# Output projection split into two contraction halves, the B-branch merge moved from Pool to the Vector engine, and the norm work moved one tile later

A Trainium2 kernel in raw Bass, reviewed for correctness before it was run.

## The reference

~~~python
import math
import jax, jax.numpy as jnp
from jax import lax
import numpy as np
D_MODEL = 1024
BATCH = 1
SEQ = 256
DEPTH = 2
HEAD_DIM = 64
MOBA_HEADS = 8
MOBA_WIDTH = MOBA_HEADS * HEAD_DIM
MOBA_BLOCK = 256
MOBA_TOPK = 3
MOBA_QCHUNK = 128
RWKV_HEADS = 8
RWKV_WIDTH = RWKV_HEADS * HEAD_DIM
DECAY_LORA = 64
ICLR_LORA = 64
GN_EPS = HEAD_DIM * 1e-5
DECAY_SCALE = math.exp(-0.5)
SWA_Q_HEADS = 8
SWA_KV_HEADS = 2
SWA_GROUP = SWA_Q_HEADS // SWA_KV_HEADS
SWA_WIDTH = SWA_Q_HEADS * HEAD_DIM
SWA_KV_WIDTH = SWA_KV_HEADS * HEAD_DIM
WINDOW = 128
SWA_BLOCK = 128
ROPE_THETA = 10000.0
LN_EPS = 1e-5
ALPHA = (2 * DEPTH) ** 0.25
BETA = (8 * DEPTH) ** -0.25
A_SPLITS = (MOBA_WIDTH, MOBA_WIDTH, MOBA_WIDTH, MOBA_WIDTH)
B_SPLITS = (RWKV_WIDTH, RWKV_WIDTH, RWKV_WIDTH, DECAY_LORA, ICLR_LORA, RWKV_WIDTH)
C_SPLITS = (SWA_WIDTH, SWA_KV_WIDTH, SWA_KV_WIDTH, SWA_WIDTH)
G_SPLITS = (D_MODEL, D_MODEL, D_MODEL)
GROUP_SPLITS = (sum(A_SPLITS), sum(B_SPLITS), sum(C_SPLITS), sum(G_SPLITS))
IN_WIDTH = sum(GROUP_SPLITS)
RWKV_IN_WIDTH = sum(B_SPLITS)
kernel_name = 'hybrid_moba_rwkv7_swa_sink_gated'
def _split(h, sizes):
    offs = np.cumsum(sizes)[:-1].tolist()
    return jnp.split(h, offs, axis=-1)
def layer_norm(x, g, b):
    xf = x.astype(jnp.float32)
    mu = xf.mean(-1, keepdims=True)
    var = jnp.square(xf - mu).mean(-1, keepdims=True)
    return ((xf - mu) * lax.rsqrt(var + LN_EPS) * g.astype(jnp.float32) + b.astype(jnp.float32)).astype(x.dtype)
def rope(x, positions):
    half = HEAD_DIM // 2
    inv = jnp.power(ROPE_THETA, -jnp.arange(half, dtype=jnp.float32) / half)
    ang = positions.astype(jnp.float32)[..., None] * inv
    cos = jnp.cos(ang)[:, :, None, :]
    sin = jnp.sin(ang)[:, :, None, :]
    xf = x.astype(jnp.float32)
    x1, x2 = xf[..., :half], xf[..., half:]
    return jnp.concatenate([x1 * cos - x2 * sin, x2 * cos + x1 * sin], axis=-1).astype(x.dtype)
def moba_attention(q, k, v):
    B, S, H, D = q.shape
    s_pad = -(-S // MOBA_BLOCK) * MOBA_BLOCK
    nb = s_pad // MOBA_BLOCK
    topk = min(MOBA_TOPK, nb)
    pad = ((0, 0), (0, s_pad - S), (0, 0), (0, 0))
    kb = jnp.pad(k, pad).reshape(B, nb, MOBA_BLOCK, H, D).transpose(0, 3, 1, 2, 4)
    vb = jnp.pad(v, pad).reshape(B, nb, MOBA_BLOCK, H, D).transpose(0, 3, 1, 2, 4)
    kmean = kb.astype(jnp.float32).mean(axis=3)
    qh = q.transpose(0, 2, 1, 3)
    bi = jnp.arange(B)[:, None, None, None]
    hi = jnp.arange(H)[None, :, None, None]
    blk_ids = jnp.arange(nb)
    offs = jnp.arange(MOBA_BLOCK)
    scale = D ** -0.5
    def chunk(c):
        q0 = c * MOBA_QCHUNK
        qc = lax.dynamic_slice_in_dim(qh, q0, MOBA_QCHUNK, axis=2)
        qpos = q0 + jnp.arange(MOBA_QCHUNK)
        own = q0 // MOBA_BLOCK
        gate = jnp.einsum('bhqd,bhnd->bhqn', qc.astype(jnp.float32), kmean)
        gate = jnp.where(blk_ids < own, gate, -jnp.inf)
        _, idx = lax.top_k(gate, topk)
        valid = idx < own
        ksel = kb[bi, hi, idx]
        vsel = vb[bi, hi, idx]
        s_sel = jnp.einsum('bhqd,bhqnkd->bhqnk', qc, ksel).astype(jnp.float32) * scale
        s_sel = jnp.where(valid[..., None], s_sel, -jnp.inf).reshape(B, H, MOBA_QCHUNK, topk * MOBA_BLOCK)
        kown = lax.dynamic_index_in_dim(kb, own, axis=2, keepdims=False)
        vown = lax.dynamic_index_in_dim(vb, own, axis=2, keepdims=False)
        s_own = jnp.einsum('bhqd,bhkd->bhqk', qc, kown).astype(jnp.float32) * scale
        kpos = own * MOBA_BLOCK + offs
        s_own = jnp.where(kpos[None, :] <= qpos[:, None], s_own, -jnp.inf)
        p = jax.nn.softmax(jnp.concatenate([s_sel, s_own], axis=-1), axis=-1).astype(v.dtype)
        p_sel = p[..., :topk * MOBA_BLOCK].reshape(B, H, MOBA_QCHUNK, topk, MOBA_BLOCK)
        p_own = p[..., topk * MOBA_BLOCK:]
        return (jnp.einsum('bhqnk,bhqnkd->bhqd', p_sel, vsel)
                + jnp.einsum('bhqk,bhkd->bhqd', p_own, vown))
    out = lax.map(chunk, jnp.arange(S // MOBA_QCHUNK))
    return out.transpose(1, 0, 3, 2, 4).reshape(B, S, H * D)
def swa_sink_attention(q, k, v, sinks):
    B, S, _, D = q.shape
    nb = S // SWA_BLOCK
    qb = q.reshape(B, nb, SWA_BLOCK, SWA_KV_HEADS, SWA_GROUP, D)
    pad = ((0, 0), (SWA_BLOCK, 0), (0, 0), (0, 0))
    kp = jnp.pad(k, pad).reshape(B, nb + 1, SWA_BLOCK, SWA_KV_HEADS, D)
    vp = jnp.pad(v, pad).reshape(B, nb + 1, SWA_BLOCK, SWA_KV_HEADS, D)
    kband = jnp.concatenate([kp[:, :-1], kp[:, 1:]], axis=2)
    vband = jnp.concatenate([vp[:, :-1], vp[:, 1:]], axis=2)
    s = jnp.einsum('bnqhgd,bnkhd->bnhgqk', qb, kband).astype(jnp.float32) * (D ** -0.5)
    qi = jnp.arange(SWA_BLOCK)[:, None]
    ki = jnp.arange(2 * SWA_BLOCK)[None, :] - SWA_BLOCK
    rel = qi - ki
    kabs = jnp.arange(nb)[:, None, None] * SWA_BLOCK + ki[None]
    mask = (rel >= 0)[None] & (rel < WINDOW)[None] & (kabs >= 0)
    s = jnp.where(mask[None, :, None, None], s, -jnp.inf)
    sink = sinks.astype(jnp.float32).reshape(SWA_KV_HEADS, SWA_GROUP)[None, None, :, :, None, None]
    m = jnp.maximum(s.max(-1, keepdims=True), sink)
    p = jnp.exp(s - m)
    denom = p.sum(-1, keepdims=True) + jnp.exp(sink - m)
    o = jnp.einsum('bnhgqk,bnkhd->bnqhgd', (p / denom).astype(v.dtype), vband)
    return o.reshape(B, S, SWA_Q_HEADS * D)
def rwkv7_time_mix(r, k, v, w_lo, a_lo, w0, w_up, a0, a_up, k_k, k_a, r_k, gn_g, gn_b):
    B, S, _ = r.shape
    H, D = RWKV_HEADS, HEAD_DIM
    f = lambda t: t.astype(jnp.float32)
    r, k, v, w_lo, a_lo = f(r), f(k), f(v), f(w_lo), f(a_lo)
    decay = jnp.exp(-DECAY_SCALE * jax.nn.sigmoid(f(w0) + jnp.tanh(w_lo) @ f(w_up)))
    a = jax.nn.sigmoid(f(a0) + a_lo @ f(a_up))
    kk = (k * f(k_k)).reshape(B, S, H, D)
    kk = kk / jnp.maximum(jnp.sqrt(jnp.sum(kk * kk, -1, keepdims=True)), 1e-12)
    k = k * (1.0 + (a - 1.0) * f(k_a))
    hd = lambda t: t.reshape(B, S, H, D)
    r4, k4, v4, w4, a4 = hd(r), hd(k), hd(v), hd(decay), hd(a)
    xs = tuple(jnp.moveaxis(t, 1, 0) for t in (r4, w4, k4, v4, kk, a4))
    def step(state, inp):
        r_t, w_t, k_t, v_t, kk_t, a_t = inp
        sa = jnp.einsum('bhvk,bhk->bhv', state, -kk_t)
        state = (state * w_t[:, :, None, :]
                 + sa[..., None] * (kk_t * a_t)[:, :, None, :]
                 + v_t[..., None] * k_t[:, :, None, :])
        return state, jnp.einsum('bhvk,bhk->bhv', state, r_t)
    state0 = jnp.zeros((B, H, D, D), jnp.float32)
    _, y = lax.scan(step, state0, xs)
    y = jnp.moveaxis(y, 0, 1)
    mu = y.mean(-1, keepdims=True)
    var = jnp.square(y - mu).mean(-1, keepdims=True)
    y = ((y - mu) * lax.rsqrt(var + GN_EPS)).reshape(B, S, H * D) * f(gn_g) + f(gn_b)
    bonus = (jnp.sum(r4 * k4 * f(r_k), -1, keepdims=True) * v4).reshape(B, S, H * D)
    return y + bonus
def hybrid_layer(x, positions, w_in, mu_rwkv, w0, w_up, a0, a_up, k_k, k_a, r_k,
                 gn_g, gn_b, sinks, w_branch_a, w_branch_b, w_branch_c, w_out, ln_g, ln_b):
    B, S, _ = x.shape
    h = x @ w_in
    hA, hB, hC, hG = _split(h, GROUP_SPLITS)
    qa, ka, va, za = _split(hA, A_SPLITS)
    qa = rope(qa.reshape(B, S, MOBA_HEADS, HEAD_DIM), positions)
    ka = rope(ka.reshape(B, S, MOBA_HEADS, HEAD_DIM), positions)
    oa = moba_attention(qa, ka, va.reshape(B, S, MOBA_HEADS, HEAD_DIM))
    hB_prev = jnp.pad(hB, ((0, 0), (1, 0), (0, 0)))[:, :S]
    hB = hB + (hB_prev - hB) * mu_rwkv
    rb, kb, vb, wlo, alo, zb = _split(hB, B_SPLITS)
    ob = rwkv7_time_mix(rb, kb, vb, wlo, alo, w0, w_up, a0, a_up, k_k, k_a, r_k, gn_g, gn_b).astype(x.dtype)
    qc, kc, vc, zc = _split(hC, C_SPLITS)
    qc = rope(qc.reshape(B, S, SWA_Q_HEADS, HEAD_DIM), positions)
    kc = rope(kc.reshape(B, S, SWA_KV_HEADS, HEAD_DIM), positions)
    oc = swa_sink_attention(qc, kc, vc.reshape(B, S, SWA_KV_HEADS, HEAD_DIM), sinks)
    ga, gb, gc = _split(hG, G_SPLITS)
    ya = (oa * jax.nn.silu(za)) @ w_branch_a
    yb = (ob * jax.nn.silu(zb)) @ w_branch_b
    yc = (oc * jax.nn.silu(zc)) @ w_branch_c
    merged = jax.nn.sigmoid(ga) * ya + jax.nn.sigmoid(gb) * yb + jax.nn.sigmoid(gc) * yc
    out = merged @ w_out
    return layer_norm(ALPHA * x + out, ln_g, ln_b)
def setup_inputs(seed: int = 0) -> dict:
    key = jax.random.key(seed)
    ks = jax.random.split(key, 24)
    L = DEPTH
    nrm = lambda k, shape, s: jax.random.normal(k, shape, jnp.float32) * s
    x = jax.random.normal(ks[0], (BATCH, SEQ, D_MODEL), jnp.float32)
    positions = jnp.broadcast_to(jnp.arange(SEQ, dtype=jnp.int32)[None, :], (BATCH, SEQ))
    return {
        'x': x,
        'positions': positions,
        'w_in': nrm(ks[1], (L, D_MODEL, IN_WIDTH), D_MODEL ** -0.5),
        'mu_rwkv': jax.random.uniform(ks[2], (L, RWKV_IN_WIDTH), jnp.float32),
        'w0': nrm(ks[3], (L, RWKV_WIDTH), 1.0),
        'w_up': nrm(ks[4], (L, DECAY_LORA, RWKV_WIDTH), 0.5 * DECAY_LORA ** -0.5),
        'a0': nrm(ks[5], (L, RWKV_WIDTH), 0.5),
        'a_up': nrm(ks[6], (L, ICLR_LORA, RWKV_WIDTH), 0.5 * ICLR_LORA ** -0.5),
        'k_k': 0.85 + nrm(ks[7], (L, RWKV_WIDTH), 0.05),
        'k_a': 1.0 + nrm(ks[8], (L, RWKV_WIDTH), 0.05),
        'r_k': nrm(ks[9], (L, RWKV_HEADS, HEAD_DIM), 0.1),
        'gn_g': 1.0 + nrm(ks[10], (L, RWKV_WIDTH), 0.05),
        'gn_b': nrm(ks[11], (L, RWKV_WIDTH), 0.01),
        'sinks': nrm(ks[12], (L, SWA_Q_HEADS), 1.0),
        'w_branch_a': nrm(ks[13], (L, MOBA_WIDTH, D_MODEL), BETA * MOBA_WIDTH ** -0.5),
        'w_branch_b': nrm(ks[14], (L, RWKV_WIDTH, D_MODEL), BETA * RWKV_WIDTH ** -0.5),
        'w_branch_c': nrm(ks[15], (L, SWA_WIDTH, D_MODEL), BETA * SWA_WIDTH ** -0.5),
        'w_out': nrm(ks[16], (L, D_MODEL, D_MODEL), BETA * D_MODEL ** -0.5),
        'ln_g': 1.0 + nrm(ks[17], (L, D_MODEL), 0.05),
        'ln_b': nrm(ks[18], (L, D_MODEL), 0.01),
    }
def reference(x, positions, w_in, mu_rwkv, w0, w_up, a0, a_up, k_k, k_a, r_k,
              gn_g, gn_b, sinks, w_branch_a, w_branch_b, w_branch_c, w_out, ln_g, ln_b):
    for l in range(DEPTH):
        x = hybrid_layer(x, positions, w_in[l], mu_rwkv[l], w0[l], w_up[l], a0[l], a_up[l],
                         k_k[l], k_a[l], r_k[l], gn_g[l], gn_b[l], sinks[l],
                         w_branch_a[l], w_branch_b[l], w_branch_c[l], w_out[l], ln_g[l], ln_b[l])
    return x
_drawn_inputs = setup_inputs
def setup_inputs(seed=0):
    import zlib
    import numpy as np
    out = dict(_drawn_inputs(seed))
    spreads = {}
    factors = {'w_up': 8.0,
     'a0': 3.396,
     'a_up': 4.314,
     'k_k': 58.789,
     'k_a': 8.0,
     'r_k': 3.877,
     'gn_g': 8.0,
     'gn_b': 64.0,
     'sinks': 8.0,
     'w_branch_a': 3.217,
     'w_branch_c': 3.332,
     'ln_b': 4.082}
    for name, (base, spread) in spreads.items():
        noise = np.random.default_rng([zlib.crc32(name.encode()), seed]).standard_normal(out[name].shape)
        drawn = base * np.exp(spread * noise) if base else spread * noise
        out[name] = __import__('jax').numpy.asarray(drawn.astype(out[name].dtype))
    for name, factor in factors.items():
        out[name] = (out[name] * factor).astype(out[name].dtype)
    return out
~~~

## The kernel before

This version passed the check below.

Parts that the change does not touch are left out, as marked.

~~~python
import math
from contextlib import ExitStack
import numpy as np
import concourse.bass as bass
from concourse import mybir
P = 128
D = 1024
SEQ = 256
DEPTH = 2
HD = 64
H = 8
W5 = 512
KT = D // P
ALPHA = (2 * DEPTH) ** 0.25
DECAY_SCALE = math.exp(-0.5)
GN_EPS = HD * 1e-5
LN_EPS = 1e-5
SCALE = HD ** -0.5
CH = 64
NC = SEQ // CH
NVEC = 17 + 28
RAW, SPL = 4, 4
ROUND = 1.5 * 2.0 ** 23
TWO_PI = (6.28125, 0.0019350051879882812, 2 * math.pi - 6.28125 - 0.0019350051879882812)
PI_MAX = 3.1415925
INPUTS = ("x", "positions", "w_in", "mu_rwkv", "w0", "w_up", "a0", "a_up", "k_k", "k_a", "r_k", "gn_g", "gn_b", "sinks",
          "w_branch_a", "w_branch_b", "w_branch_c", "w_out", "ln_g", "ln_b", "consts")
LEAD = 3
C_ID, C_BO, C_CEN = 0, 128, 256
C_MSK = 384
C_M16, C_M32 = 512, 576
C_RST = 640
C_INV = C_RST + SEQ
C_SEL2 = C_INV + 32
C_SEL8 = C_SEL2 + 2
C_EYE16 = C_SEL8 + 512
C_NEG = C_EYE16 + 256
C_ALL = C_NEG + 256
UNITS = [
    ("lora", "T", "w_in", 3584, 128, 8), ("r", "T", "w_in", 2048, W5, 8), ("k", "T", "w_in", 2560, W5, 8),
    ("v", "T", "w_in", 3072, W5, 8), ("Aq", "N", "w_in", 0, W5, 8), ("Ak", "N", "w_in", 512, W5, 8),
    ("Av", "N", "w_in", 1024, W5, 8), ("Cq", "N", "w_in", 4224, W5, 8), ("Ckv", "N", "w_in", 4736, 256, 8),
    ("zA", "T", "w_in", 1536, W5, 8), ("GA0", "N", "w_in", 5504, W5, 8), ("GA1", "N", "w_in", 6016, W5, 8),
    ("bA0", "N", "w_branch_a", 0, W5, 4), ("bA1", "N", "w_branch_a", 512, W5, 4),
    ("zC", "T", "w_in", 4992, W5, 8), ("GC0", "N", "w_in", 7552, W5, 8), ("GC1", "N", "w_in", 8064, W5, 8),
    ("bC0", "N", "w_branch_c", 0, W5, 4), ("bC1", "N", "w_branch_c", 512, W5, 4),
    ("zB", "T", "w_in", 3712, W5, 8), ("GB0", "N", "w_in", 6528, W5, 8), ("GB1", "N", "w_in", 7040, W5, 8),
    ("bB0", "N", "w_branch_b", 0, W5, 4), ("bB1", "N", "w_branch_b", 512, W5, 4),
    ("o0", "N", "w_out", 0, W5, 8), ("o1", "N", "w_out", 512, W5, 8),
]
UIDX = {u[0]: i for i, u in enumerate(UNITS)}
TILES = []
for _u, (_n, _lay, _src, _c, _w, _k) in enumerate(UNITS):
    _step = {128: 4, 256: 4, W5: 2}[_w]
    TILES += [(_u, _k0, _step) for _k0 in range(0, _k, _step)]
NT = len(TILES)
assert NT % RAW == 0 and NT % SPL == 0 and len(UNITS) % 2 == 0
LAST = {u: max(n for n, t in enumerate(TILES) if t[0] == u) for u in range(len(UNITS))}
def _attn(x, g0):
    out = []
    for g in range(6):
        out += [(g0 + 2 * g, "sc", x, g), (g0 + 2 * g + 2, "pt", x, g), (g0 + 2 * g + 3, "pv", x, g)]
    return out + [(g0 + 7, "ot", x, 0), (g0 + 15, "ot", x, 1)]
MIXED = ("lora", "r", "k", "v", "zB")
WORK = [(-1, "xt", t, h) for t in range(2) for h in range(2)] + [(-1, "vec")]
WORK += [(3, "dec", i) for i in range(2)] + [(3, "icl", i) for i in range(2)]
WORK += [(10, "nss", "k"), (12, "nrt", "k"), (13, "nrb", "k", 0), (13, "nrb", "k", 1)]
WORK += [(14, "vt", 0), (14, "vt", 1)]
WORK += [(19, "qt", "Aq", 0), (19, "qt", "Aq", 1), (23, "qt", "Ak", 0), (23, "qt", "Ak", 1)]
WORK += _attn("A", 24) + [(22, "bon", 0), (22, "bon", 1)]
WORK += [(23 + i, "rs", i // 4, (i % 4) // 2, i % 2) for i in range(8)]
WORK += [(36, "qt", "Cq", 0), (36, "qt", "Cq", 1), (37, "qt", "Ck", 0), (37, "qt", "Ck", 1)] + _attn("C", 38)
for _i, (_c, _t) in enumerate([(c, t) for c in range(2) for t in range(2)]):
    WORK += [(41 + _i // 2, "w1", _c, _t), (44 + _i // 2, "t1", _c, _t), (46 + _i // 2, "tt1", _c, _t),
             (48 + _i // 2, "w2", _c, _t), (51 + _i // 2, "tt2", _c, _t)]
WORK += [(53, "bt", "b", 0), (53, "bt", "b", 1), (54, "bt", "k", 0), (54, "bt", "k", 1)]
for _c in range(NC):
    WORK += [(54 + 3 * _c, "cp", _c), (55 + 3 * _c, "cu", _c), (56 + 3 * _c, "cy", _c)]
    WORK += [(56 + 3 * _c, "cs", _c)] if _c < NC - 1 else []
WORK += [(67, "cen", 0), (67, "cen", 1), (68, "nss", "y"), (70, "nrt", "y"), (71, "nrb", "y", 0), (71, "nrb", "y", 1)]
WORK += [(79, "mt", t, h) for t in range(2) for h in range(2)]
WORK = [w for _, w in sorted(enumerate(WORK), key=lambda e: (e[1][0], e[0]))]
GAP = {w[1:]: w[0] for w in WORK}
WIDX = {w[1:]: i for i, w in enumerate(WORK)}
def release(w):
    kind = w[0]
    renamed = {"xt": "xtl", "mt": "mtl", "sc": "exp"}
    on_act = ("vec", "dec", "icl", "nrt", "vt", "qt", "sc", "pt", "ot", "w1", "w2", "bt", "cp", "cy", "cen")
    return ("act" if kind in on_act else "dve", (renamed.get(kind, kind),) + w[1:])
def unit_release(name):
    if name in MIXED:
        return "dve", ("shift", name)
    if name in ("Aq", "Ak", "Cq"):
        return "dve", ("rope", name, 1)
    if name == "Ckv":
        return "dve", ("ropek", 1)
    if name == "Av":
        return "act", ("Av",)
    if name[0] == "z":
        return "dve", ("sz", name[1])
    if name[0] == "G":
        return "act", ("gate", name)
    return "dve", ("bmul" if name[0] == "b" else "res", name)
G_STEP = {"A": 41, "C": 55, "B": 74}
def _order(eng):
# ... lines 106 to 113 left out
    for n in range(NT + 1):
# ... lines 115 to 129 left out
            else:
                out += [(n, "shift", name)] if name in MIXED else []
                out += [(n, "rope", name, t) for t in range(2)] if name in ("Aq", "Ak", "Cq") else []
                out += [(n, "ropek", t) for t in range(2)] if name == "Ckv" else []
                out += [(n, "sz", name[1])] if name in ("zA", "zC") else []
                out += [(n, "bmul", name)] if name[0] == "b" else []
                out += [(n, "res", name)] if name[0] == "o" else []
        for w in WORK:
            if w[0] == n - 1 and n > 0:
                if w[1] == "sc":
                    out += [(n, "exp" if eng == "act" else "max") + w[2:]]
                elif w[1] == "mt":
                    out += [(n, "mth" if eng == "act" else "mtl") + w[2:]]
                elif release(w[1:])[0] == eng:
                    out += [(n,) + w[1:]]
        if eng == "act":
            out += [(n, "en"), (n, "ex"), (n, "ei"), (n, "ec")] if n == 8 else []
            out += [(n, "ghi", x) for x in "ACB" if G_STEP[x] == n]
        else:
            out += {5: [(n, "ld"), (n, "scan")], 9: [(n, "ta")], 15: [(n, "k2")], 16: [(n, "ara")], 17: [(n, "kb")]}.get(n, [])
            out += [(n, "sub", n - 35)] if 35 <= n < 38 else []
            out += [(n, "gn")] if n == 72 else []
            for x in "ACB":
                out += [(n, "g", x), (n, "glo", x)] if G_STEP[x] == n else []
    if eng == "dve":
        out += [(NT, "stats"), (NT, "norm", 0), (NT, "norm", 1)]
    return out
PE_ORDER = [w for w in WORK if w[0] == -1]
for _n in range(NT):
    PE_ORDER += [(_n, "tile", _n)] + [w for w in WORK if w[0] == _n]
ACT_ORDER, DVE_ORDER = _order("act"), _order("dve")
POOL_ORDER = [(0, k) for k in ("zero", "cx", "rnk", "arr", "rk", "kt", "lm1", "lm2", "states", "addC0", "addC1", "rny", "addB0", "addB1", "rstd")]
ORDER = dict(pe=PE_ORDER, act=ACT_ORDER, dve=DVE_ORDER, pool=POOL_ORDER)
PER = {e: len(o) for e, o in ORDER.items()}
NUM = {e: {w[1:]: i + 1 for i, w in enumerate(o)} for e, o in ORDER.items()}
LINKS = dict(dve=88, pool=1)
def constants():
    c = np.zeros((P, C_ALL), np.float32)
    i = np.arange(P)
    c[:, C_ID:C_ID + P] = np.eye(P)
    same = (i[:, None] // HD) == (i[None, :] // HD)
    c[:, C_BO:C_BO + P] = same
    c[:, C_CEN:C_CEN + P] = np.eye(P) - same / HD
    s, t = (i % CH)[:, None], np.arange(CH)[None, :]
    c[:, C_MSK:C_MSK + CH] = s < t
    c[:, C_MSK + CH:C_MSK + 2 * CH] = s <= t
    c[:, C_M16:C_M16 + CH] = (s // 32 == t // 32) & (s // 16 != t // 16)
    c[:, C_M32:C_M32 + CH] = s // 32 != t // 32
    c[:, C_RST:C_RST + SEQ] = (np.arange(SEQ) % CH != 0)
    half = HD // 2
    c[:, C_INV:C_INV + half] = np.power(np.float32(10000.0), -np.arange(half, dtype=np.float32) / half)
    c[:, C_SEL2] = i < HD
    c[:, C_SEL2 + 1] = i >= HD
    for j in range(4):
        for h in range(2):
            c[2 * j + h, C_SEL8 + j * P + h * HD:C_SEL8 + j * P + (h + 1) * HD] = 1
    c[:, C_EYE16:C_EYE16 + 256] = np.eye(16).reshape(-1)
# ... lines 187 to 190 left out
def hybrid_trunk(nc, x, positions, w_in, mu_rwkv, w0, w_up, a0, a_up, k_k, k_a, r_k, gn_g, gn_b, sinks,
                 w_branch_a, w_branch_b, w_branch_c, w_out, ln_g, ln_b, consts, out):
    f32, f32r, bf16, i32 = mybir.dt.float32, mybir.dt.float32r, mybir.dt.bfloat16, mybir.dt.int32
    ACT, ALU, AX = mybir.ActivationFunctionType, mybir.AluOpType, mybir.AxisListType
    weights = dict(w_in=w_in, w_branch_a=w_branch_a, w_branch_b=w_branch_b, w_branch_c=w_branch_c, w_out=w_out)
    blocks = nc.dram_tensor("blocks", (P, 256), f32, kind="Internal").ap()
    inverses = nc.dram_tensor("inverses", (P, 512), f32, kind="Internal").ap()
    with ExitStack() as ctx:
        def sb(name, cols, dt=f32, rows=P):
            return ctx.enter_context(nc.sbuf_tensor(name, [rows, cols], dt))
# ... lines 201 to 219 left out
        S = [None, q_tr[:, 0:512], q_tr[:, 512:1024], k_tr[:, 0:512]]
# ... lines 221 to 231 left out
        pb = [ctx.enter_context(nc.psum_tensor(f"pb{i}", [P, W5], f32)) for i in range(4)]
        wb = [ctx.enter_context(nc.psum_tensor(f"wb{i}", [P, W5], f32)) for i in range(4)]
        def sem(name):
            return ctx.enter_context(nc.semaphore(name))
# ... lines 236 to 244 left out
        MUROW = {"lora": 12, "r": 0, "k": 4, "v": 8, "zB": 13}
        TDST = {"lora": lora, "r": r_t, "k": k_t, "v": v_t, "zB": k_t}
# ... lines 247 to 278 left out
        def linker(name, l):
            n = [0]
            def link():
                n[0] += 1
                return l * LINKS[name] + n[0]
# ... lines 284 to 286 left out
        def _(sp):
# ... lines 288 to 292 left out
            for l in range(DEPTH):
# ... lines 294 to 299 left out
                if l:
                    sp.wait_ge(dve_done, at("dve", "gn", back=True))
                sp.dma_start(vrow[0:17, :], mu_rwkv[ly, :].rearrange("a (r c) -> (a r) c", c=P)).then_inc(vec_in, 16)
                for i, v in ((0, w0), (1, a0), (2, k_k), (3, k_a), (5, gn_g), (6, gn_b)):
# ... lines 304 to 308 left out
                for n, (u, k0, kn) in enumerate(TILES):
# ... lines 310 to 319 left out
                    if n == 45:
                        sp.wait_ge(dve_done, at("dve", "sub", 2))
                        sp.dma_start(inverses[:, :], tmp[:, 256:768]).then_inc(t_out, 16)
                    if n == 46:
                        sp.wait_ge(t_out, l * 16 + 16)
                        sp.wait_ge(pool_done, at("pool", "zero"))
                        for i, dst in enumerate((T, TT)):
                            for blk in range(8):
# ... lines 328 to 346 left out
        def _(pe):
# ... lines 348 to 351 left out
            for l in range(DEPTH):
                at = counter(l)
                def fill(w):
# ... lines 355 to 380 left out
                    elif kind == "nss":
                        src = b_t if a[0] == "k" else ysq
                        pe.wait_ge(act_done, at("act", *(("ksq",) if a[0] == "k" else ("cen", 1))))
                        for t in range(2):
                            for j in range(4):
                                last = mm(b[:, t * 8 + 2 * j:t * 8 + 2 * j + 2], jt(src, j, t), cst[:, C_SEL2:C_SEL2 + 2], start=True, stop=True)
                    elif kind == "nrt":
                        pe.wait_ge(pool_done, at("pool", "rn" + a[0]))
                        for t in range(2):
                            last = tr(b[0:8, t * P:(t + 1) * P], rn[:, t * 8:(t + 1) * 8], ident)
                    elif kind == "nrb":
                        pe.wait_ge(act_done, at("act", "nrt", a[0]))
                        for q in range(2):
                            j = 2 * a[1] + q
# ... lines 395 to 403 left out
                    elif kind == "bon":
                        pe.wait_ge(pool_done, at("pool", "rk"))
                        for q in range(2):
                            j = 2 * a[0] + q
# ... lines 408 to 451 left out
                    elif kind == "rs":
                        t, par, half = a
                        pe.wait_ge(pool_done, at("pool", "kt"))
                        pe.wait_ge(dve_done, at("dve", "kb"))
                        p0 = 64 * par
# ... lines 457 to 463 left out
                    elif kind in ("w1", "w2", "t1", "tt1", "tt2"):
# ... lines 465 to 467 left out
                        if kind == "w1":
                            pe.wait_ge(t_in, l * 256 + 256)
                            pe.wait_ge(pool_done, at("pool", "lm1"))
                        elif kind == "w2":
                            pe.wait_ge(pool_done, at("pool", "lm2"))
                            pe.wait_ge(dve_done, at("dve", "t1", 1, 1))
                        elif kind == "tt2":
# ... lines 475 to 502 left out
                        for j in range(4):
                            o = slice(t * W5 + j * P, t * W5 + (j + 1) * P)
                            mm(b[:, j * P:(j + 1) * P], btok[r, o], uch[r, o], start=True, stop=False)
                            last = mm(b[:, j * P:(j + 1) * P], ktok[r, o], vtok[r, o], start=False, stop=True)
                    elif kind == "cy":
                        c, t, r = a[0], a[0] // 2, rows(a[0])
                        pe.wait_ge(dve_done, at("dve", "cu", c))
                        if c > 0:
                            for j in range(4):
                                mm(b[:, j * CH:(j + 1) * CH], S[c][:, j * P:(j + 1) * P],
                                   ar[:, (j * NC + c) * 128 + 64:(j * NC + c + 1) * 128], start=(j == 0), stop=False, skip_group_check=True)
                        for h in range(8):
                            vc = slice(t * W5 + h * HD, t * W5 + (h + 1) * HD)
                            o = b[64 * (h % 2):64 * (h % 2) + 64, (h // 2) * CH:(h // 2 + 1) * CH]
                            mm(o, uch[r, vc], scm[r, sco(h, t, 1)], start=(c == 0 and h < 2), stop=False, skip_group_check=True)
                            last = mm(o, vtok[r, vc], scm[r, sco(h, t, 3)], start=False, stop=(h >= 6), skip_group_check=True)
                    elif kind == "cen":
                        pe.wait_ge(act_done, at("act", "cy", NC - 1))
                        last = mm(b[:, :], centre, yt[:, a[0] * 512:(a[0] + 1) * 512], start=True, stop=True)
                    elif kind == "mt":
                        t, h = a
                        pe.wait_ge(pool_done, at("pool", "addB1"))
                        for q in range(4):
                            last = tr(b[:, q * P:(q + 1) * P], merged[:, t * D + (4 * h + q) * P:t * D + (4 * h + q + 1) * P], ident)
                    last.then_inc(pe_done, 1)
                def project(n):
                    u, k0, kn = TILES[n]
                    name, lay, _, _, width, _ = UNITS[u]
                    first, final = k0 == 0, n == LAST[u]
                    pe.wait_ge(act_done, at("act", "hi", n))
                    pe.wait_ge(dve_done, at("dve", "lo", n))
                    if first:
                        e, m = unit_release(UNITS[(u - 2) % len(UNITS)][0])
                        if l or not u < 2:
                            pe.wait_ge(done[e], at(e, *m, back=u < 2))
                        if name == "lora":
                            pe.wait_ge(act_done, at("act", "xth", 1, 1))
                            pe.wait_ge(dve_done, at("dve", "xtl", 1, 1))
                        elif name == "o0":
                            pe.wait_ge(act_done, at("act", "mth", 1, 1))
                            pe.wait_ge(dve_done, at("dve", "mtl", 1, 1))
                        elif name[0] == "b":
                            pe.wait_ge(act_done, at("act", "ghi", name[1]))
                            pe.wait_ge(dve_done, at("dve", "glo", name[1]))
                    ahi, alo = (g_hi, g_lo) if name[0] == "b" else (xt_hi, xt_lo)
                    hi, lo = w_hi[:, slot(n)], w_lo[:, slot(n)]
                    if lay == "T":
                        for kk in range(kn):
                            ah, al = jt(ahi, k0 + kk), jt(alo, k0 + kk)
                            for j in range(width // P):
                                o = pbank(name, j // 2)[:, (j % 2) * SEQ:(j % 2 + 1) * SEQ]
                                cs = slice(kk * width + j * P, kk * width + (j + 1) * P)
                                mm(o, hi[:, cs], ah, start=(first and kk == 0 and j % 2 == 0), stop=False, skip_group_check=True)
                                mm(o, hi[:, cs], al, start=False, stop=False, skip_group_check=True)
                                last = mm(o, lo[:, cs], ah, start=False, stop=(final and kk == kn - 1), skip_group_check=True)
                    else:
                        for t in range(2):
                            o = pbank(name, t)[:, 0:width]
                            for kk in range(kn):
                                cs = slice(kk * width, (kk + 1) * width)
                                ah, al = jt(ahi, k0 + kk, t), jt(alo, k0 + kk, t)
                                mm(o, ah, hi[:, cs], start=(first and kk == 0), stop=False)
                                mm(o, ah, lo[:, cs], start=False, stop=False)
                                last = mm(o, al, hi[:, cs], start=False, stop=(final and kk == kn - 1))
                    last.then_inc(pe_done, 1)
                for _, *m in PE_ORDER:
# ... lines 569 to 573 left out
        def _(act):
            A = nc.scalar.activation
# ... lines 576 to 587 left out
            for l in range(DEPTH):
                at = counter(l)
                def run(kind, *a):
# ... lines 591 to 629 left out
                    if kind == "ex":
                        act.wait_ge(pool_done, at("pool", "cx"))
                        return A(ld, ld, ACT.Exp).then_inc(act_done, 1)
                    if kind == "ei":
# ... lines 634 to 694 left out
                    if kind == "ztanh":
                        name = "z" + a[0]
                        act.wait_ge(pe_done, at("pe", "tile", LAST[UIDX[name]]))
                        if a[0] == "A":
                            act.wait_ge(dve_done, at("dve", "kb"))
                            act.wait_ge(pool_done, at("pool", "kt"))
                        else:
                            act.wait_ge(dve_done, at("dve", "glo", {"C": "A", "B": "C"}[a[0]]))
# ... lines 703 to 707 left out
                    if kind == "gate":
# ... lines 709 to 712 left out
                        else:
                            act.wait_ge(dve_done, at("dve", "bmul", "b" + {"C": "A", "B": "C"}[name[1]] + name[2]))
                        for t in range(2):
                            last = A(gate[:, t * D + c * 512:t * D + (c + 1) * 512], pbank(name, t)[:, :], ACT.Tanh, scale=0.5)
# ... lines 717 to 728 left out
        def _(dve):
# ... lines 730 to 754 left out
            for l in range(DEPTH):
                at = counter(l)
                link, links = linker("dve", l)
                def run(kind, *a):
# ... lines 759 to 818 left out
                    if kind == "k2":
                        dve.wait_ge(dve_done, at("dve", "nrb", "k", 1))
                        return stt(k_t[:, :], tmp[:, :], 1.0, k_t[:, :], ALU.add, ALU.mult).then_inc(dve_done, 1)
                    if kind == "ara":
                        dve.wait_ge(act_done, at("act", "ex"))
# ... lines 824 to 826 left out
                    if kind == "kb":
                        tt(b_t[:, :], b_t[:, :], iclr, ALU.mult).then_inc(dve_chain, 1)
                        dve.wait_ge(dve_chain, link())
                        dve.wait_ge(act_done, at("act", "en"))
                        return tt(b_t[:, :], b_t[:, :], en[:, :], ALU.mult).then_inc(dve_done, 1)
# ... lines 832 to 835 left out
                    if kind in ("rope", "ropek"):
# ... lines 837 to 855 left out
                        tt(sw, src.rearrange("p (n two d) -> p n two d", two=2, d=32)[:, :, ::-1, :], sin2, ALU.mult).then_inc(dve_chain, 1)
                        dve.wait_ge(dve_chain, link())
                        last = tt(o, o, rswap[:, 0:n * HD].rearrange("p (n d) -> p n d", d=HD), ALU.add)
                        if kind == "ropek":
                            last.then_inc(dve_chain, 1)
                            dve.wait_ge(dve_chain, link())
                            last = nc.vector.tensor_copy(kd[:, :, 1, :], kd[:, :, 0, :])
                        return last.then_inc(dve_done, 1)
                    if kind == "max":
# ... lines 865 to 872 left out
                        nc.vector.reduce_max(mx[:, o4:o4 + n], wbank("sc", *a)[:, :].rearrange("p (n k) -> p n k", n=n), AX.X).then_inc(dve_chain, 1)
                        dve.wait_ge(dve_chain, link())
                        if x_ == "A":
                            return ts(nb[:, o4:o4 + n], mx[:, o4:o4 + n], -SCALE, None, ALU.mult).then_inc(dve_done, 1)
# ... lines 877 to 879 left out
                        stt(nb[:, o4:o4 + n], mx[:, o4:o4 + n], -SCALE, nsink[:, sk], ALU.mult, ALU.min).then_inc(dve_chain, 1)
                        dve.wait_ge(dve_chain, link())
                        return tt(esk[:, o4:o4 + n], sink[:, sk], nb[:, o4:o4 + n], ALU.add).then_inc(dve_done, 1)
                    if kind == "pv":
                        x_, g = a
# ... lines 885 to 887 left out
                        if x_ == "C":
                            tt(den[:, o4:o4 + n], den[:, o4:o4 + n], esk[:, o4:o4 + n], ALU.add).then_inc(dve_chain, 1)
                            dve.wait_ge(dve_chain, link())
                        nc.vector.reciprocal(rec[:, o4:o4 + n], den[:, o4:o4 + n]).then_inc(dve_chain, 1)
                        dve.wait_ge(dve_chain, link())
                        if g >= 2:
                            dve.wait_ge(act_done, at("act", "ot", x_, 0))
# ... lines 895 to 904 left out
                    if kind == "sub":
                        if a[0] == 0:
                            dve.wait_ge(lb_in, l * 16 + 16)
                            nc.vector.tensor_copy(X, cst[:, C_EYE16:C_EYE16 + 256]).then_inc(dve_chain, 1)
                            dve.wait_ge(dve_chain, link())
                        else:
                            dve.wait_ge(dve_done, at("dve", "sub", a[0] - 1))
                        x3, l3 = X.rearrange("p (t c) -> p t c", c=16), lb.rearrange("p (s t) -> p s t", t=16)
                        for s in range(5 * a[0], 5 * a[0] + 5):
                            n, c = 15 - s, s + 1
                            pr = subt[:, 0:n * c].rearrange("p (t c) -> p t c", c=c)
                            tt(pr, l3[:, s, s + 1:16].unsqueeze(2).to_broadcast([P, n, c]),
                                    x3[:, s, 0:c].unsqueeze(1).to_broadcast([P, n, c]), ALU.mult).then_inc(dve_chain, 1)
                            dve.wait_ge(dve_chain, link())
                            last = tt(x3[:, s + 1:16, 0:c], x3[:, s + 1:16, 0:c], pr, ALU.add)
                            if s < 5 * a[0] + 4:
                                last.then_inc(dve_chain, 1)
                                dve.wait_ge(dve_chain, link())
                        if a[0] == 2:
                            last.then_inc(dve_chain, 1)
                            dve.wait_ge(dve_chain, link())
                            last = nc.vector.tensor_copy(XT.rearrange("p (c t) -> p c t", t=16), X.rearrange("p (t c) -> p c t", c=16))
                        return last.then_inc(dve_done, 1)
                    if kind in ("t1", "tt1", "tt2"):
                        dst = T if kind == "t1" else TT
                        o = dst[rows(a[0]), a[1] * 512:(a[1] + 1) * 512]
                        return tt(o, o, b[rows(a[0]), :], ALU.add).then_inc(dve_done, 1)
                    if kind == "cu":
                        c = a[0]
                        return nc.vector.tensor_copy(uch[rows(c), (c // 2) * W5:(c // 2 + 1) * W5], b[rows(c), :]).then_inc(dve_done, 1)
                    if kind == "cs":
                        c = a[0]
                        dve.wait_ge(pool_done, at("pool", "states"))
                        for p_ in range(2):
                            r = slice(64 * p_, 64 * p_ + 64)
# ... lines 940 to 943 left out
                            else:
                                tt(blk(S[c + 1]), blk(b), blk(S[c]), ALU.add).then_inc(dve_chain, 1)
                                dve.wait_ge(dve_chain, link())
                                last = tt(blk(S[c + 1]), blk(S[c + 1]), e, ALU.mult)
                        return last.then_inc(dve_done, 1)
                    if kind == "gn":
                        dve.wait_ge(dve_done, at("dve", "nrb", "y", 1))
                        for j in range(4):
                            last = ts(jt(b_t, j), jt(b_t, j), vec(GG, j), vec(GB, j), ALU.mult, ALU.add)
                        last.then_inc(dve_chain, 1)
                        dve.wait_ge(dve_chain, link())
                        return tt(v_t[:, :], v_t[:, :], b_t[:, :], ALU.add).then_inc(dve_done, 1)
                    if kind == "sz":
                        dve.wait_ge(act_done, at("act", "ztanh", a[0]))
                        for t in range(2):
                            o = sz[:, t * 512:(t + 1) * 512]
                            last = stt(o, o, 1.0, z_part(a[0], t), ALU.add, ALU.mult)
                        return last.then_inc(dve_done, 1)
                    if kind == "g":
                        dve.wait_ge(dve_done, at("dve", "sz", a[0]))
                        if a[0] == "B":
                            dve.wait_ge(dve_done, at("dve", "gn"))
                        else:
                            dve.wait_ge(act_done, at("act", "ot", a[0], 1))
                        return stt(sz[:, :], {"A": o_A, "C": o_C, "B": v_t}[a[0]][:, :], 0.5, sz[:, :], ALU.mult, ALU.mult).then_inc(dve_done, 1)
                    if kind == "glo":
                        dve.wait_ge(act_done, at("act", "ghi", a[0]))
                        return tt(g_lo[:, :], sz[:, :], g_hi[:, :].bitcast(f32), ALU.subtract).then_inc(dve_done, 1)
                    if kind == "bmul":
                        name, c = a[0], int(a[0][2])
                        dve.wait_ge(pe_done, at("pe", "tile", LAST[UIDX[name]]))
                        dve.wait_ge(act_done, at("act", "gate", "G" + name[1:]))
                        if name[1] != "A" and name != "bC0":
                            dve.wait_ge(pool_done, at("pool", "add" + {"bC1": "C0", "bB0": "C1", "bB1": "B0"}[name]))
                        for t in range(2):
                            cols = slice(t * D + c * 512, t * D + (c + 1) * 512)
                            o = merged[:, cols] if name[1] == "A" else tmp[:, t * 512:(t + 1) * 512]
                            last = stt(o, gate[:, cols], 1.0, pbank(name, t)[:, :], ALU.add, ALU.mult)
                        return last.then_inc(dve_done, 1)
                    if kind == "res":
                        name, c = a[0], int(a[0][1])
                        dve.wait_ge(pe_done, at("pe", "tile", LAST[UIDX[name]]))
                        for t in range(2):
                            o = xres[:, t * D + c * 512:t * D + (c + 1) * 512]
                            last = stt(o, o, ALPHA, pbank(name, t)[:, :], ALU.mult, ALU.add)
                        return last.then_inc(dve_done, 1)
                    if kind == "stats":
                        dve.wait_ge(dve_done, at("dve", "res", "o1"))
                        for i in range(4):
                            last = nc.vector.bn_stats(stat[:, i * 6:(i + 1) * 6], xres[:, i * 512:(i + 1) * 512])
                        last.then_inc(dve_chain, 1)
                        dve.wait_ge(dve_chain, link())
                        for t in range(2):
                            last = nc.vector.bn_aggr(agg[:, 2 * t:2 * t + 2], stat[:, t * 12:(t + 1) * 12])
                        last.then_inc(dve_chain, 1)
                        dve.wait_ge(dve_chain, link())
                        return ts(rstd[:, :], agg[:, :].rearrange("p (t two) -> p t two", two=2)[:, :, 1], LN_EPS, None, ALU.add).then_inc(dve_done, 1)
                    if kind == "norm":
                        t = a[0]
                        dve.wait_ge(pool_done, at("pool", "rstd"))
                        dve.wait_ge(ln_in, l * 32 + 32)
                        o = xres[:, t * D:(t + 1) * D]
                        ts(o, o, agg[:, 2 * t:2 * t + 1], rstd[:, t:t + 1], ALU.subtract, ALU.mult).then_inc(dve_chain, 1)
                        dve.wait_ge(dve_chain, link())
                        tt(o, o, lnp[:, 0:D], ALU.mult).then_inc(dve_chain, 1)
                        dve.wait_ge(dve_chain, link())
                        return tt(o, o, lnp[:, D:2 * D], ALU.add).then_inc(dve_done, 1)
                    raise ValueError(kind)
                for i, (_, *m) in enumerate(DVE_ORDER):
# ... lines 1013 to 1017 left out
        def _(pool):
            tt = nc.gpsimd.tensor_tensor
            pool.wait_ge(angles_ready, 1)
            for l in range(DEPTH):
                at = counter(l)
                link, links = linker("pool", l)
                def run(kind):
                    if kind == "zero":
                        if l:
                            pool.wait_ge(dve_done, at("dve", "norm", 1, back=True))
                        nc.gpsimd.memset(T[:, :], 0.0).then_inc(pool_chain, 1)
                        pool.wait_ge(pool_chain, link())
                        return nc.gpsimd.memset(TT[:, :], 0.0).then_inc(pool_done, 1)
                    if kind == "cx":
                        pool.wait_ge(dve_done, at("dve", "scan"))
                        return tt(ld, cum, ld, ALU.subtract).then_inc(pool_done, 1)
                    if kind in ("rnk", "rny"):
                        pool.wait_ge(dve_done, at("dve", "nss", kind[2]))
                        return tt(rn[:, :], ss[:, :], mhalf[:, :], ALU.pow).then_inc(pool_done, 1)
                    if kind == "arr":
                        pool.wait_ge(act_done, at("act", "ei"))
                        pool.wait_ge(dve_done, at("dve", "shift", "r"))
                        o = ar[:, :].rearrange("p (n two t) -> p n two t", two=2, t=CH)[:, :, 1, :]
                        return tt(o, r_t.rearrange("p (n t) -> p n t", t=CH), cum.rearrange("p (n t) -> p n t", t=CH), ALU.mult).then_inc(pool_done, 1)
                    if kind == "rk":
                        pool.wait_ge(dve_done, at("dve", "k2"))
                        return tt(tmp[:, :], r_t, k_t[:, :], ALU.mult).then_inc(pool_done, 1)
                    if kind == "kt":
                        pool.wait_ge(act_done, at("act", "en"))
                        pool.wait_ge(pool_done, at("pool", "rk"))
                        return tt(k_t[:, :], k_t[:, :], en[:, :], ALU.mult).then_inc(pool_done, 1)
                    if kind in ("lm1", "lm2"):
                        if kind == "lm1":
# ... lines 1051 to 1056 left out
                        return tt(LM[:, :].rearrange("p (n c) -> p n c", c=CH), scm[:, :].rearrange("p (n c) -> p n c", c=256)[:, :, 0:CH],
                                  mask.unsqueeze(1).to_broadcast([P, 16, CH]), ALU.mult).then_inc(pool_done, 1)
                    if kind == "states":
                        pool.wait_ge(pe_done, at("pe", "sc", "C", 5))
                        nc.gpsimd.memset(q_tr[:, :], 0.0)
                        return nc.gpsimd.memset(k_tr[:, 0:512], 0.0).then_inc(pool_done, 1)
                    if kind == "rstd":
                        pool.wait_ge(dve_done, at("dve", "stats"))
                        return tt(rstd[:, :], rstd[:, :], mhalf[:, 0:2], ALU.pow).then_inc(pool_done, 1)
                    c = int(kind[4])
                    pool.wait_ge(dve_done, at("dve", "bmul", "b" + kind[3:]))
                    for t in range(2):
                        o = merged[:, t * D + c * 512:t * D + (c + 1) * 512]
                        last = tt(o, o, tmp[:, t * 512:(t + 1) * 512], ALU.add)
                    return last.then_inc(pool_done, 1)
                for i, (_, m) in enumerate(POOL_ORDER):
                    if i:
                        pool.wait_ge(pool_done, at("pool", POOL_ORDER[i - 1][1]))
                    run(m)
                assert links[0] == LINKS["pool"], links
def kernel(**inputs):
# ... lines 1078 to 1081 left out
    for name in INPUTS:
        a = np.ascontiguousarray(constants() if name == "consts" else inputs[name])
        arrays[f"in_{name}"] = a
        args.append(nc.dram_tensor(f"in_{name}", a.shape, mybir.dt.from_np(a.dtype), kind="ExternalInput").ap())
    args.append(nc.dram_tensor("out_x", (1, SEQ, D), mybir.dt.float32, kind="ExternalOutput").ap())
# ... lines 1087 to 1090 left out
~~~

## The change

The tail of each layer should no longer wait for the whole merged tensor to be transposed before the output projection begins. The `o0` and `o1` tiles are interleaved so that the first contraction half of both units runs after merged columns 0–511 are transposed and before columns 512–1023 are. The B-branch add moves from Pool into the Vector engine's `bmul`, which removes a cross-engine hop on the critical path. The `nss`/`nrt`/`nrb` work and `gn` each move one tile later, so that PE does not stall on their producers.

~~~diff
--- before.py
+++ after.py
@@ -49,11 +49,12 @@
     ("o0", "N", "w_out", 0, W5, 8), ("o1", "N", "w_out", 512, W5, 8),
 ]
 UIDX = {u[0]: i for i, u in enumerate(UNITS)}
 TILES = []
-for _u, (_n, _lay, _src, _c, _w, _k) in enumerate(UNITS):
+for _u, (_n, _lay, _src, _c, _w, _k) in enumerate(UNITS[:-2]):
     _step = {128: 4, 256: 4, W5: 2}[_w]
     TILES += [(_u, _k0, _step) for _k0 in range(0, _k, _step)]
+TILES += [(_u, _k0 + _i, 2) for _k0 in (0, 4) for _u in (len(UNITS) - 2, len(UNITS) - 1) for _i in (0, 2)]
 NT = len(TILES)
 assert NT % RAW == 0 and NT % SPL == 0 and len(UNITS) % 2 == 0
 LAST = {u: max(n for n, t in enumerate(TILES) if t[0] == u) for u in range(len(UNITS))}
 def _attn(x, g0):
@@ -63,9 +64,9 @@
     return out + [(g0 + 7, "ot", x, 0), (g0 + 15, "ot", x, 1)]
 MIXED = ("lora", "r", "k", "v", "zB")
 WORK = [(-1, "xt", t, h) for t in range(2) for h in range(2)] + [(-1, "vec")]
 WORK += [(3, "dec", i) for i in range(2)] + [(3, "icl", i) for i in range(2)]
-WORK += [(10, "nss", "k"), (12, "nrt", "k"), (13, "nrb", "k", 0), (13, "nrb", "k", 1)]
+WORK += [(11, "nss", "k"), (13, "nrt", "k"), (14, "nrb", "k", 0), (14, "nrb", "k", 1)]
 WORK += [(14, "vt", 0), (14, "vt", 1)]
 WORK += [(19, "qt", "Aq", 0), (19, "qt", "Aq", 1), (23, "qt", "Ak", 0), (23, "qt", "Ak", 1)]
 WORK += _attn("A", 24) + [(22, "bon", 0), (22, "bon", 1)]
 WORK += [(23 + i, "rs", i // 4, (i % 4) // 2, i % 2) for i in range(8)]
@@ -76,10 +77,10 @@
 WORK += [(53, "bt", "b", 0), (53, "bt", "b", 1), (54, "bt", "k", 0), (54, "bt", "k", 1)]
 for _c in range(NC):
     WORK += [(54 + 3 * _c, "cp", _c), (55 + 3 * _c, "cu", _c), (56 + 3 * _c, "cy", _c)]
     WORK += [(56 + 3 * _c, "cs", _c)] if _c < NC - 1 else []
-WORK += [(67, "cen", 0), (67, "cen", 1), (68, "nss", "y"), (70, "nrt", "y"), (71, "nrb", "y", 0), (71, "nrb", "y", 1)]
-WORK += [(79, "mt", t, h) for t in range(2) for h in range(2)]
+WORK += [(67, "cen", 0), (67, "cen", 1), (69, "nss", "y"), (71, "nrt", "y"), (72, "nrb", "y", 0), (72, "nrb", "y", 1)]
+WORK += [(79 + 4 * h, "mt", t, h) for h in range(2) for t in range(2)]
 WORK = [w for _, w in sorted(enumerate(WORK), key=lambda e: (e[1][0], e[0]))]
 GAP = {w[1:]: w[0] for w in WORK}
 WIDX = {w[1:]: i for i, w in enumerate(WORK)}
 def release(w):
@@ -147,9 +148,9 @@
             out += [(n, "ghi", x) for x in "ACB" if G_STEP[x] == n]
         else:
             out += {5: [(n, "ld"), (n, "scan")], 9: [(n, "ta")], 15: [(n, "k2")], 16: [(n, "ara")], 17: [(n, "kb")]}.get(n, [])
             out += [(n, "sub", n - 35)] if 35 <= n < 38 else []
-            out += [(n, "gn")] if n == 72 else []
+            out += [(n, "gn")] if n == 73 else []
             for x in "ACB":
                 out += [(n, "g", x), (n, "glo", x)] if G_STEP[x] == n else []
     if eng == "dve":
         out += [(NT, "stats"), (NT, "norm", 0), (NT, "norm", 1)]
@@ -157,13 +158,13 @@
 PE_ORDER = [w for w in WORK if w[0] == -1]
 for _n in range(NT):
     PE_ORDER += [(_n, "tile", _n)] + [w for w in WORK if w[0] == _n]
 ACT_ORDER, DVE_ORDER = _order("act"), _order("dve")
-POOL_ORDER = [(0, k) for k in ("zero", "cx", "rnk", "arr", "rk", "kt", "lm1", "lm2", "states", "addC0", "addC1", "rny", "addB0", "addB1", "rstd")]
+POOL_ORDER = [(0, k) for k in ("zero", "cx", "rnk", "arr", "rk", "kt", "lm1", "lm2", "states", "addC0", "addC1", "rny", "rstd")]
 ORDER = dict(pe=PE_ORDER, act=ACT_ORDER, dve=DVE_ORDER, pool=POOL_ORDER)
 PER = {e: len(o) for e, o in ORDER.items()}
 NUM = {e: {w[1:]: i + 1 for i, w in enumerate(o)} for e, o in ORDER.items()}
-LINKS = dict(dve=88, pool=1)
+LINKS = dict(dve=90, pool=1)
 def constants():
     c = np.zeros((P, C_ALL), np.float32)
     i = np.arange(P)
     c[:, C_ID:C_ID + P] = np.eye(P)
@@ -520,9 +521,9 @@
                         pe.wait_ge(act_done, at("act", "cy", NC - 1))
                         last = mm(b[:, :], centre, yt[:, a[0] * 512:(a[0] + 1) * 512], start=True, stop=True)
                     elif kind == "mt":
                         t, h = a
-                        pe.wait_ge(pool_done, at("pool", "addB1"))
+                        pe.wait_ge(dve_done, at("dve", "bmul", f"bB{h}"))
                         for q in range(4):
                             last = tr(b[:, q * P:(q + 1) * P], merged[:, t * D + (4 * h + q) * P:t * D + (4 * h + q + 1) * P], ident)
                     last.then_inc(pe_done, 1)
                 def project(n):
@@ -537,14 +538,14 @@
                             pe.wait_ge(done[e], at(e, *m, back=u < 2))
                         if name == "lora":
                             pe.wait_ge(act_done, at("act", "xth", 1, 1))
                             pe.wait_ge(dve_done, at("dve", "xtl", 1, 1))
-                        elif name == "o0":
-                            pe.wait_ge(act_done, at("act", "mth", 1, 1))
-                            pe.wait_ge(dve_done, at("dve", "mtl", 1, 1))
                         elif name[0] == "b":
                             pe.wait_ge(act_done, at("act", "ghi", name[1]))
                             pe.wait_ge(dve_done, at("dve", "glo", name[1]))
+                    if name == "o0" and k0 % 4 == 0:
+                        pe.wait_ge(act_done, at("act", "mth", 1, k0 // 4))
+                        pe.wait_ge(dve_done, at("dve", "mtl", 1, k0 // 4))
                     ahi, alo = (g_hi, g_lo) if name[0] == "b" else (xt_hi, xt_lo)
                     hi, lo = w_hi[:, slot(n)], w_lo[:, slot(n)]
                     if lay == "T":
                         for kk in range(kn):
@@ -973,13 +974,18 @@
                         name, c = a[0], int(a[0][2])
                         dve.wait_ge(pe_done, at("pe", "tile", LAST[UIDX[name]]))
                         dve.wait_ge(act_done, at("act", "gate", "G" + name[1:]))
                         if name[1] != "A" and name != "bC0":
-                            dve.wait_ge(pool_done, at("pool", "add" + {"bC1": "C0", "bB0": "C1", "bB1": "B0"}[name]))
+                            dve.wait_ge(pool_done, at("pool", "add" + {"bC1": "C0", "bB0": "C1", "bB1": "C1"}[name]))
                         for t in range(2):
                             cols = slice(t * D + c * 512, t * D + (c + 1) * 512)
                             o = merged[:, cols] if name[1] == "A" else tmp[:, t * 512:(t + 1) * 512]
                             last = stt(o, gate[:, cols], 1.0, pbank(name, t)[:, :], ALU.add, ALU.mult)
+                        if name[1] == "B":
+                            last.then_inc(dve_chain, 1)
+                            dve.wait_ge(dve_chain, link())
+                            halves2 = merged[:, :].rearrange("p (t c) -> p t c", t=2)[:, :, c * 512:(c + 1) * 512]
+                            last = tt(halves2, halves2, tmp[:, :].rearrange("p (t c) -> p t c", t=2), ALU.add)
                         return last.then_inc(dve_done, 1)
                     if kind == "res":
                         name, c = a[0], int(a[0][1])
                         dve.wait_ge(pe_done, at("pe", "tile", LAST[UIDX[name]]))
~~~

## The check

The check is the build for the chip, then a run in the instruction-level simulator with its race detector on. The run must end, and the outputs must be finite and agree with the reference within bounds. The ways it can end:

A. it passes
B. a data race: two accesses to the same memory (SBUF, PSUM or DRAM) that nothing orders, a PSUM bank conflict among them
C. a semaphore race: a wait that different increments can meet, or an increment or clear that is not ordered with a wait and can change what the wait sees
D. deadlock or hang: instructions wait on each other for ever, whether the build finds the cycle, the simulator stops, or the run times out
E. NaN or inf turns up in an output or on the way
F. wrong values: finite, but they differ from the reference by more than the check allows
G. a read of memory that was never written or still holds another tile's data, or an access out of bounds
H. the build refuses the kernel: no space, an operand or instruction that the hardware rules do not allow, or a check of the builder such as low-precision accumulation
I. the chip stops the program with an error

## The review, before the run

**Tile numbering.** Units 0–23 still give tiles 0–79. The new line appends 80,81 = o0 (k0 0,2), 82,83 = o1 (0,2), 84,85 = o0 (4,6) and 86,87 = o1 (4,6). NT stays 88, so both modulus asserts hold. `LAST` becomes 85 for o0 and 87 for o1. `first = k0 == 0` fires at 80 and 82, and `final` at 85 and 87. Each unit gets one start and one stop per bank.

**PSUM.** Both accumulation groups are now open at once. The release rule `UNITS[(u - 2) % len(UNITS)]` means consecutive units use alternate `pb` pairs, so o0 and o1 sit in different banks. The Trainium skill's "PSUM — Partial Sum Buffer" says a starting matmul clears bits only in its own bank and quadrants, so o1's start leaves o0's partial sums alone. Tile 80 waits for `bmul bB0` and tile 82 for `bmul bB1`. `res o0` follows tile 85 while PE writes the other pair.

**Transposed operand.** `mt` gives (0,0),(1,0) after tile 79 and (0,1),(1,1) after tile 83.
- Tile 80 waits for `mth`/`mtl` (1,0) and tile 84 for (1,1). The t=0 items come earlier in ACT and DVE order.
- Tiles 82 and 86 inherit those waits, because PE runs in order.
- The h=1 writes to `xt_hi`/`xt_lo` touch j=4..7, while tiles 80–83 read j=0..3.
- The last reader of `xt_hi` as x is tile 75, ahead of every `mt` on PE.

**merged.** `mt` h=0 waits only for `bmul bB0`. That item waits for Pool `addC1`, which follows `addC0`, so columns 0–511 of both t halves are final. `bmul bB1` may run beside `mt (1,0)`. It writes 512–1023 and 1536–2047, while PE reads 1024–1535. The bytes are disjoint, although the strided `halves2` spans the range PE reads. Pool `arr` already writes interleaved halves of `ar` through the same kind of strided view.

**tmp.** The two `stt` writes are followed by `last.then_inc(dve_chain, 1)` and a link wait before the add reads them. The skill's "VectorE: DVE Perf Modes" requires such a semaphore for a same-engine read after write. `bB0` overwrites `tmp` after `addC1` has read it. `bB1` overwrites it after the `bB0` add, later on the same in-order engine, given a wait between them in the lines left out. Shapes match: `merged` viewed as [P,2,1024] and cut to [P,2,512], `tmp` viewed as [P,2,512].

**Counts.** Two new links per layer take 88 to 90, matching `LINKS` and the assert. Pool drops two items, and `PER` and `NUM` are derived from the list. The visible waits on `addB0`/`addB1` were replaced (`mt`, and the `bB1` map to `C1`).

**Moved norm work.** `nss k` is released at DVE step 12, `nrt k` at ACT step 14 and `nrb k` at DVE step 15. In step 15 the WORK loop runs before the `k2` entry, so `k2` still follows `nrb k 1`. For y, `nrb` is released at step 73, ahead of `gn` at 73 and `g B` at 74. The WORK sequence around these items keeps its order, so the rotation of `wb` banks is unchanged except for the swapped middle `mt` pair. Those still follow `nrt y` and `nrb y 0`, released long before.

**Deadlock.** PE's `mt` h=0 needs DVE step 78. ACT and DVE step 80 need PE only through `mt (1,0)`, and tile 80 needs those. `mt` h=1 needs `bB1` in step 80, and step 84 needs only PE up to `mt (1,1)`. No cycle appears.

**Numerics.** The additions are the same and the contraction order within each output is unchanged.

**Least trusted.** The overlap of the strided B1 add with `mt (1,0)` deserves the least trust, then the omitted lines: a unit-end test in `_order` based on adjacent tiles instead of `LAST`, or a leftover `addB` name.

Chances: A 86%, B 5%, C 1%, D 3%, E 0.5%, F 2%, G 0.5%, H 1.5%, I 0.5%.

Forecast: A

## The result

The version passed the check.

## Which parts matter

Each of these was run through the same check:

- the change without its part at lines 541 to 547 (from `elif name == "o0":`) of the kernel before: deadlocked ("DeadlockException: Deadlock detected! / simulate(): machine quiescent with 13 timeline(s) still parked — deadlock: /   core 0 I-3129: parked on SemWait { wait: SyncWait { sync_type: semaphore, id: 101, ant_name: Some("act_done"), wait_mode: sem_ge_imm, wait_value: Some(188), wait_reg: None }, receive_overhead_ns: 12 }")

## Why

The change holds because each shortened wait moved together with the work it covers. The one slip that was run shows how this can go wrong.

**The gate on the transposed operand.** With this change, PE's code order near the end of a layer is as follows:
- tile 79, then `mt (0,0)` and `mt (1,0)`;
- tiles 80 to 83;
- `mt (0,1)` and `mt (1,1)`;
- tiles 84 to 87.

Tiles 80, 81, 84 and 85 belong to `o0`. The new gate `if name == "o0" and k0 % 4 == 0:` fires at k0 = 0 (tile 80) and k0 = 4 (tile 84). It waits on `at("act", "mth", 1, k0 // 4)` and the matching `mtl`. Each wait therefore points to an `mt` that lies before it on PE. The `o1` tiles come later in the same stream and need no gate of their own.

**The slip that was run.** With that part left out, the old branch under `first` stays. Tile 80 then waits for `mth 1,1` and `mtl 1,1`. Those entries evacuate the output of `mt (1,1)`, which PE issues only after tile 83. The waiter is PE at tile 80 and the missing work stands later in PE's own stream. PE waits for ACT and DVE, and they wait for PE. The run deadlocked with 13 timelines parked, one of them on `act_done` at 188. The message does not name the engine. Part of the ACT order is left out, so 188 cannot be counted back to `mth 1,1`. The cycle above is read from the code and agrees with the result.

**Two open groups in PSUM.** Among the `o0` and `o1` tiles, `start=(first and kk == 0)` is true only at tiles 80 and 82, so tiles 84 and 86 add to what is already there. By `(u - 2) % len(UNITS)`, `o0` follows `bB0` and `o1` follows `bB1` in the alternating banks, though `pbank` itself is left out. On that reading neither start clears the other's bits. Sharing one bank pair would lose the first half's sums (not run).

**Operand halves.** `mt` with h = 1 feeds j = 4 to 7 while tiles 80 to 83 read j = 0 to 3, so the overwrite does not touch what is being read.

**`merged`.** `mt` with h reads columns 512h to 512h+511 of one t half and waits for `bmul` of `bB{h}`, which completes exactly those columns in both halves. The `bB1` add writes columns 512–1023 and 1536–2047. `mt (1,0)` reads 1024–1535, so the bytes are disjoint. The race detector raised nothing.

**`tmp`.** `bB0` waits for Pool's `addC1`. Within each B `bmul`, `last.then_inc(dve_chain, 1)` and `link()` order the two `stt` writes before the add that reads them.

**Counts.** Two new links per layer take 88 to 90. At 88, the second layer's link values would start two too low (not run).

**Not settled.** The printed code does not show whether anything beyond the engine's order keeps `bB1`'s write to `tmp` after `bB0`'s add has read it. The norm work moved by one tile was never run apart from the rest, so its effect is unknown. No timing is shown.

## On a chip

The pass leaves open whether a chip gives the same sums with the `o0` and `o1` groups open at once. The Trainium skill's "PSUM — Partial Sum Buffer" says the chip raises no error when one group's start clears another's bits, so only a comparison of outputs would show it. Whether the earlier start of the output projection saves time rests on nothing shown.

## The review in hindsight

The forecast was right. The deciding step was "Tile 80 waits for `mth`/`mtl` (1,0) and tile 84 for (1,1)", set beside the list that puts `mt` h=1 after tile 83. That pairing of each wait with its place in PE's order is what the deadlocked run breaks. The checks of `start`, of j = 4..7 against j = 0..3, and of the `merged` columns also hold as written.

At least two claims go a little beyond the printed code. The review says 90 is "matching `LINKS` and the assert", but the printed assert is Pool's; the DVE one is not shown. It also orders the `bB1` overwrite of `tmp` by "the same in-order engine" alone, where only unprinted lines could show whether a wait stands there too.

It named the strided `bB1` add as least trusted and did not list the `o0` gate. The only part shown to be needed by a run is the gate, and going back to the old wait is a deadlock.

## What to carry to other kernels

When a block of work is split and part of it moves later in an engine's stream, find every wait on the moved part and check that none stands earlier in that same stream than the instruction that leads to its release. A wait for the last piece, harmless while all pieces came first, becomes a deadlock once the consumer starts between the pieces in that stream. When accumulation groups that each carry a start are interleaved, check also that no two of them share a PSUM bank and quadrant and that only the first matmul of each carries the start.
